# A change to a kernel

A Trainium2 kernel in Tile. Each change is traced through the code before it is run; then its result is given, and at the end why.

## The inputs

From the reference program:

~~~python
D_MODEL = 1024
BATCH = 1
SEQ = 1024
DEPTH = 2
DEC_BATCH = 1
DEC_SEQ = 32
PAST_LEN = 1024
CHUNK = 64
Q_BLOCK = 128
N_META = 16
RMS_EPS = 1e-6
NEG_INF = -1e30
HEAD_DIM = 64
GDN_HEADS = D_MODEL // 128
GDN_DK = 128
GDN_DV = 128
GDN_QKV = GDN_HEADS * (2 * GDN_DK + GDN_DV)
CONV_W = 4
SSM_WIDTH = D_MODEL // 2
SSM_GROUP = 16
SSM_GROUPS = SSM_WIDTH // SSM_GROUP
SSM_STATE = 64
FOX_HEADS = D_MODEL // 128
DIFF_HEADS = D_MODEL // 256
DIFF_V = 2 * HEAD_DIM
ROT_DIM = HEAD_DIM // 4
ROPE_THETA = 500000.0
FFN_HIDDEN = ((8 * D_MODEL + 3 * 256 - 1) // (3 * 256)) * 256
EVEN_PROJ_SIZES = (GDN_QKV, GDN_HEADS * GDN_DV, GDN_HEADS, GDN_HEADS, SSM_WIDTH)
EVEN_PROJ = sum(EVEN_PROJ_SIZES)
EVEN_MIX = GDN_HEADS * GDN_DV + SSM_WIDTH
ODD_PROJ_SIZES = (FOX_HEADS * HEAD_DIM,) * 3 + (FOX_HEADS,) + (2 * DIFF_HEADS * HEAD_DIM,) * 2 + (DIFF_HEADS * DIFF_V,)
ODD_PROJ = sum(ODD_PROJ_SIZES)
ODD_MIX = FOX_HEADS * HEAD_DIM + DIFF_HEADS * DIFF_V
~~~

The reference program's inputs, by name, type and shape:

~~~text
x_prompt: float32 [1, 1024, 1024]
x_sample: float32 [1, 32, 1024]
state_conv: float32 [1, 1, 3, 3072]
state_delta: float32 [1, 1, 8, 128, 128]
state_ssm_re: float32 [1, 1, 32, 64]
state_ssm_im: float32 [1, 1, 32, 64]
cache_fox_k: float32 [1, 1, 1024, 8, 64]
cache_fox_v: float32 [1, 1, 1024, 8, 64]
cache_fox_logf: float32 [1, 1, 1024, 8]
cache_diff_k: float32 [1, 1, 1024, 8, 64]
cache_diff_v: float32 [1, 1, 1024, 4, 128]
meta_tokens: float32 [16, 1024]
norm_mix: float32 [2, 1024]
norm_ffn: float32 [2, 1024]
norm_final: float32 [1024]
w_in_even: float32 [1, 1024, 4624]
w_out_even: float32 [1, 1536, 1024]
conv_w: float32 [1, 4, 3072]
gdn_a_log: float32 [1, 8]
gdn_dt_bias: float32 [1, 8]
gdn_out_norm: float32 [1, 128]
ssm_lambda_re: float32 [1, 32, 64]
ssm_lambda_im: float32 [1, 32, 64]
ssm_log_dt: float32 [1, 32]
ssm_b_re: float32 [1, 32, 64, 16]
ssm_b_im: float32 [1, 32, 64, 16]
ssm_c_re: float32 [1, 32, 16, 64]
ssm_c_im: float32 [1, 32, 16, 64]
ssm_d: float32 [1, 512]
ssm_glu_w: float32 [1, 512, 512]
ssm_glu_b: float32 [1, 512]
w_in_odd: float32 [1, 1024, 3080]
w_out_odd: float32 [1, 1024, 1024]
fox_f_bias: float32 [1, 8]
diff_lambda: float32 [1, 4, 64]
diff_out_norm: float32 [1, 128]
ffn_w1: float32 [2, 1024, 2816]
ffn_w3: float32 [2, 1024, 2816]
ffn_w2: float32 [2, 2816, 1024]
~~~

## The kernel

This version passes the check below. Parts that the changes do not touch are left out, as marked.

~~~python
import math
from contextlib import ExitStack
import numpy as np
import concourse.bacc as bacc, concourse.tile as tile, concourse.bass as bass
from concourse import mybir
F32 = mybir.dt.float32
F32R = mybir.dt.float32r
BF = mybir.dt.bfloat16
AF = mybir.ActivationFunctionType
OP = mybir.AluOpType
PSUM = bass.MemoryType.PSUM
T = 1072
CH = [(0, 360), (360, 720), (720, 1072)]
D = 1024
HID = 2816
SQ = 448
class Cx:
    pass
def tpool(tc, name, bufs=1, space=None, side=None):
    kw = {} if space is None else {"space": space}
    if side:
        kw["side"] = side
    return tc.tile_pool(name=name, bufs=bufs, reuse_waits="tile", **kw)
def f(ap):
    return ap.bitcast(F32)
def split(cx, src, h, l, scale=None, eng=None):
    nc = cx.nc
    if scale is None:
        nc.scalar.activation(h, src, AF.Copy)
        (eng or nc.vector).tensor_sub(l, src, f(h))
    else:
        nc.scalar.activation(h, src, AF.Copy, scale=scale)
        nc.vector.scalar_tensor_tensor(l, src, scale, f(h), op0=OP.mult, op1=OP.subtract)
def load_w(cx, src, n, pool=None, nm="", bufs=2, eng=None, sub=None):
# ... lines 35 to 40 left out
    raw = pool.tile([128, m], F32, name=nm + "wraw", bufs=bufs)
    (eng or nc.sync).dma_start(raw[:, :n], src)
    h = pool.tile([128, m], F32R, name=nm + "wh", bufs=bufs)
    l = pool.tile([128, m], F32R, name=nm + "wl", bufs=bufs)
    split(cx, raw[:, :n], h[:, :n], l[:, :n], eng=sub)
    return h, l
def load_wt(cx):
    return [cx.wp.tile([128, 1024], dt, name=n, bufs=2) for n, dt in (("wraw", F32), ("wh", F32R), ("wl", F32R))]
def mm3(cx, ps, w, mov, kt, M, c0, c1, start=True, stop=True):
    nc = cx.nc
    wh, wl = w
    for k in range(kt):
        a = wh[:, k * M:(k + 1) * M]
        b = wl[:, k * M:(k + 1) * M]
        h, l = mov[k]
        nc.tensor.matmul(ps, a, h[:, c0:c1], start=start and k == 0, stop=False)
        nc.tensor.matmul(ps, a, l[:, c0:c1], start=False, stop=False)
        nc.tensor.matmul(ps, b, h[:, c0:c1], start=False, stop=stop and k == kt - 1)
def norm_r(cx, acc, r, c0, c1, n=D, ps=None):
    nc = cx.nc
    p = cx.ps.tile([128, 512], F32, name="pm", bufs=cx.npm) if ps is None else ps
    accs = acc if isinstance(acc, list) else [acc]
    cuts = [(i, c, min(c + 128, c1)) for i, c in enumerate(range(c0, c1, 128))]
    q = p[:, 508:512]
    for i, a, b in cuts:
# ... lines 66 to 71 left out
    for i, a, b in cuts:
        nc.tensor.matmul(p[:, a - c0:b - c0], s[:b - a, i:i + 1].to_broadcast([b - a, 128]), cx.ident[:b - a, :b - a], start=True, stop=True)
    nc.scalar.activation(r[:, c0:c1], p[:, :c1 - c0], AF.Copy)
def sq_acc(cx, x, acc, k, c0, c1, eng=None):
    nc = cx.nc
    if k == 0:
        nc.scalar.activation(acc[:, c0:c1], x[:, c0:c1], AF.Square)
        return
    s = cx.sqt()[:, :c1 - c0]
    nc.scalar.activation(s, x[:, c0:c1], AF.Square)
    (eng or nc.gpsimd).tensor_add(acc[:, c0:c1], acc[:, c0:c1], s)
def open_psum(cx, first=True):
    if first:
        cx.pses = ExitStack()
        cx.pd = cx.pses.enter_context(tpool(cx.tc, "epm", space=PSUM))
    cx.psF = ExitStack()
    cx.ps = cx.psF.enter_context(tpool(cx.tc, "fps", space=PSUM))
    n = [0]
    def pmt():
        n[0] += 1
        return cx.ps.tile([128, 512], F32, name="pm", bufs=6) if n[0] % 4 else pm2(cx)
    cx.pmt = pmt
def pm2(cx):
    return cx.pd.tile([128, 512], F32, name="pm", bufs=2)
HN = T // 2
HC = HN // 2
PAIRS = (1, 2, 3, 0)
UNITS = (
# ... lines 100 to 102 left out
    [("us", n, 1) for n in ("T2", "T3", "T4")] + [("us", "T2", 2)] +
    [("u7", "T1", 1), ("u7", "T1", 2), ("u8", "T1", 3), ("u8", "T1", 0)] + [("u8", "B22", i) for i in PAIRS] +
    [("mv", n, 2) for n in ("T3", "T4")] + [("mv", "B11", i) for i in PAIRS] +
    [("mv", n, i) for i in (3, 0) for n in ("T2", "T3", "T4")] + [("mv", "B21", i) for i in PAIRS],
)
def open_fa(cx):
    cx.fA = ExitStack()
    pa = cx.fA.enter_context(tpool(cx.tc, "fa"))
    cx.slot = lambda nm, bufs, dt=F32: pa.tile([128, T], dt, name=nm, bufs=bufs)
def open_fb(cx, layer, more):
    cx.fB = ExitStack()
    pb = cx.fB.enter_context(tpool(cx.tc, "fb"))
    mk = dict(more, mv=lambda: cx.slot("mv", 16, F32R), ot=lambda: cx.slot("ot", 3, F32R),
              us=lambda: pb.tile([128, T], F32R, name="us", bufs=4 if layer else 9))
    kinds = [u[0] for u in UNITS[layer] if u[0] != "mv"]
    n = [0]
    def us():
        n[0] += 1
        return mk[kinds[(n[0] - 1) % 12]]()
    cx.us, cx.sab = us, lambda: pb.tile([128, T], F32, name="sab", bufs=4)
    B = {n: {} for n in ("B11", "B21", "B22", "T1", "T2", "T3", "T4")}
# ... lines 124 to 127 left out
def new_mov(cx):
    return [(cx.slot("mv", 16, F32R), cx.slot("mv", 16, F32R)) for k in range(8)]
def prep(cx, mov, gain, c0, c1):
    for k in range(8):
        split(cx, cx.X[k][:, c0:c1], mov[k][0][:, c0:c1], mov[k][1][:, c0:c1], scale=gain[:, k:k + 1])
def s_parts(cx, src, dst, scale=None, eng=None):
    split(cx, src, dst[:, :HN], dst[:, HN:], scale=scale, eng=eng)
# ... lines 135 to 147 left out
def s_block(cx, B, gain, nm):
    n0, n1 = slice(0, HN), slice(HN, T)
    h, n = {"B11": (0, n0), "B21": (4, n0), "T1": (0, None), "B22": (4, n1)}[nm]
    for i in PAIRS:
        x, g = cx.X[i + h], gain[:, i + h:i + h + 1]
        if n is None:
            d = cx.sab()[:, n0]
            cx.nc.vector.tensor_sub(d, x[:, n1], x[:, n0])
            s_parts(cx, d, B[nm][i], scale=g)
        else:
            s_parts(cx, x[:, n], B[nm][i], scale=g)
def s_all(cx, B, gain):
    s_early(cx, B, gain, 1)
    s_early(cx, B, gain, 2)
    s_block(cx, B, gain, "B11")
    s_early(cx, B, gain, 3)
    s_early(cx, B, gain, 0)
    for nm in ("B21", "T1", "B22"):
        s_block(cx, B, gain, nm)
def two(ap):
    return ap.rearrange("p (b n) -> p b n", b=2)
def quad(cx, raws, B, first, eng):
# ... lines 170 to 181 left out
    def product(w, nm, to):
        cx.nop += 1
        op = cx.wp.tile([128, 1024], F32R, name=("wh", "wl")[cx.nop % 2], bufs=2)
        split(cx, w, op[:, :512], op[:, 512:])
        new = to not in bank
        if new:
            bank[to] = cx.ps.tile([128, 1024], F32, name="pq", bufs=3)
# ... lines 189 to 210 left out
FG = [(4, 'mv'), (4, 'mv'), (6, 'us'), (5, 'mv'), (3, 'us')]
def ffn(cx, w1, w3, w2, B, chunks, done, out=None):
# ... lines 213 to 215 left out
    ud = cx.dp.tile([22, 128, T], F32, name="ud%d" % cx.nud)
    xk = cx.dp.tile([8, 128, T], F32, name="xk%d" % cx.nud)
# ... lines 218 to 221 left out
    with tpool(cx.tc, "sps", space=PSUM) as cx.ps:
        for t in range(0, 22, 2):
            wa = [cx.wp.tile([128, 1024], F32, name="wraw", bufs=2) for e in range(2)]
# ... lines 225 to 229 left out
            def gate(o, p):
                if t == 0:
                    for c in CH:
                        norm_r(cx, cx.acc, r, *c, ps=pm2(cx))
                v.tensor_mul(two(o), p, two(r[:, :HN]))
# ... lines 235 to 237 left out
            for o in (o1, o2):
                nc.scalar.activation(o, o, AF.Silu)
                g.tensor_mul(o, o, r)
            u1, u2 = quad(cx, wb, B, lambda o, p: v.tensor_mul(two(o), p, two(o1[:, :HN])), g if t else v)
            v.tensor_mul(u1[:, HN:], u1[:, HN:], o1[:, HN:])
            v.tensor_mul(u2, u2, o2)
            for e, u in enumerate((u1, u2)):
                nc.sync.dma_start(ud[t + e], u)
    cx.ps = None
    open_psum(cx, False)
    X = cx.X = cx.new_x()
    ht = 0
    for gi, (n, where) in enumerate(FG):
# ... lines 251 to 262 left out
        def w2m(m):
            return w2[m][:, ht * 128:(ht + n) * 128]
# ... lines 265 to 271 left out
        else:
            w = []
            for m in range(0, 8, 2):
                raw, h, l = ([cx.wp.tile([128, 1024], F32, name="wraw", bufs=2), cx.us(), cx.us()] if m < 6 else load_wt(cx))
# ... lines 276 to 290 left out
def setup(cx, tc, ctx):
    cx.tc, cx.nc = tc, tc.nc
    nc = tc.nc
    cx.cp = ctx.enter_context(tc.tile_pool(name="const", bufs=1))
    cx.wp = ctx.enter_context(tc.tile_pool(name="w", bufs=2))
    pass
    cx.ones = cx.cp.tile([128, 128], F32, name="ones")
    nc.vector.memset(cx.ones, 1.0)
    cx.eps = cx.cp.tile([128, 1], F32, name="eps")
    nc.vector.memset(cx.eps, 1e-6)
def setup2(cx, tc, ctx, I):
    nc = tc.nc
    cx.npm, cx.ngp = 4, 4
    cx.dp = ctx.enter_context(tc.tile_pool(name="dr", bufs=1, space=bass.MemoryType.DRAM))
    cx.ident = cx.cp.tile([128, 128], F32, name="ident")
    nc.gpsimd.dma_start(cx.ident, I['ident'])
    cx.gain = cx.cp.tile([128, 5, 8], F32, name="gain")
    nc.sync.dma_start(cx.gain, I['gains'])
    cx.accp = ctx.enter_context(tc.tile_pool(name="accp", bufs=1))
    cx.acc = cx.accp.tile([128, T], F32, name="acc")
    cx.xd = cx.dp.tile([8, 128, T], F32, name="xd")
    def open_x(side="right"):
        cx.xs = ExitStack()
        xp = cx.xs.enter_context(tpool(tc, "xp", 8, side=side))
        cx.cslot = lambda: xp.tile([128, T], F32, name="xslot", bufs=6)
        cx.sqt = lambda: xp.tile([128, SQ], F32, name="sq", bufs=2)
        cx.xraw = lambda: xp.tile([128, T], F32, name="xraw", bufs=2)
        cx.new_x = lambda: [cx.xraw() if k in (1, 5) else cx.cslot() for k in range(8)]
    cx.open_x = open_x
    cx.nud = cx.nop = 0
TG = 1104
GAP = 32
C0 = [0] + [80 + 128 * c for c in range(8)]
def cmul(eng, o, a, b, t, neg_im=False, alt=None):
    ar, ai = a
    br, bi = b
    alt = alt or eng
    alt.tensor_mul(t[1], ai, bi)
    eng.tensor_mul(t[0], ar, br)
    alt.tensor_mul(t[2], ai, br)
    eng.tensor_mul(o[1], ar, bi)
    eng.tensor_sub(o[0], t[0], t[1])
    if neg_im:
        eng.scalar_tensor_tensor(o[1], o[1], -1.0, t[2], op0=OP.mult, op1=OP.subtract)
    else:
        eng.tensor_add(o[1], o[1], t[2])
def softplus(cx, out, y, e, u):
    nc = cx.nc
    nc.scalar.activation(e, y, AF.Abs)
    nc.scalar.activation(e, e, AF.Exp, scale=-1.0)
    nc.vector.tensor_scalar_add(u, e, 1.0)
    nc.scalar.activation(out, u, AF.Ln)
    nc.vector.tensor_scalar(u, u, -1.0, 1e-30, op0=OP.add, op1=OP.max)
    nc.vector.reciprocal(u, u)
    nc.vector.tensor_mul(e, e, u)
    nc.vector.scalar_tensor_tensor(out, out, 1e-30, e, op0=OP.max, op1=OP.mult)
    nc.vector.scalar_tensor_tensor(out, y, 0.0, out, op0=OP.max, op1=OP.add)
def bc(ap, n):
    return ap.to_broadcast(list(ap.shape[:-1]) + [n]) if ap.shape[-1] == 1 else ap.unsqueeze(len(ap.shape)).to_broadcast(list(ap.shape) + [n])
def sincos(cx, tl, th, n):
    nc = cx.nc
    outs = []
    MAGIC = 12582912.0
# ... lines 354 to 358 left out
    for sh in (0.0, math.pi / 2):
        k, r = tl(n), tl(n)
        nc.vector.tensor_scalar(k, th, 1 / (2 * math.pi), sh / (2 * math.pi), op0=OP.mult, op1=OP.add)
        nc.vector.tensor_scalar_add(k, k, MAGIC)
# ... lines 363 to 366 left out
        if sh:
            nc.vector.tensor_scalar_add(r, r, sh)
        nc.vector.tensor_scalar(r, r, lim, -lim, op0=OP.min, op1=OP.max)
        nc.scalar.activation(r, r, AF.Sin)
        outs.append(r)
    return outs
SB = {'M': 1, 'D': 4, 'Y': 4, 'ys': 2, 'wU': 2}
NP = 4
class S5:
    def __init__(self, cx, I, O):
        self.cx, self.I, self.O = cx, I, O
        self.usc = cx.dp.tile([512, 8, 135], F32, name="usc")
        self.hsc = cx.dp.tile([16, 16, 2, 240], F32, name="hsc")
        self.ysc = cx.dp.tile([32, 16, 8, 135], F32, name="ysc")
    def wide(self, nm):
        return self.p.tile([128, 270 * NP], F32, name=nm, bufs=SB.get(nm, 1))
    def slot(self, nm):
        return self.p.tile([128, (144 if nm == "ca" else 270 if nm == "ys" else 136) * NP], F32, name="s" + nm, bufs=SB.get(nm, 2))
    def temps(self):
        return [self.p.tile([128, 576], F32, name="st", bufs=6) for x in range(3)]
    def params(self):
# ... lines 388 to 390 left out
        used = [0]
        def tl(*s):
            n = math.prod(s)
            t = cx.acc[:, used[0]:used[0] + n]
            used[0] += n
            if len(s) == 2:
                return t.rearrange("p (a b) -> p a b", a=s[0])
            return t if len(s) == 1 else t.rearrange("p (a b c) -> p a b c", a=s[0], b=s[1])
        prm = tl(5, 16)
        nc.gpsimd.dma_start(prm, I['s5p'])
        self.prm = prm
        lr, dt, mag, th = (tl(16) for i in range(4))
        li = prm[:, 1]
        v.tensor_scalar_min(lr, prm[:, 0], -1e-4)
# ... lines 405 to 407 left out
        v.tensor_mul(th, li, dt)
        sn, cs = sincos(cx, tl, th, 16)
        t = [tl(16) for i in range(3)]
        pw = tl(2, 16, 9)
        v.memset(pw[:, 0, :, 0:1], 1.0)
        v.memset(pw[:, 1, :, 0:1], 0.0)
        ar, ai = pw[:, 0, :, 1], pw[:, 1, :, 1]
        v.tensor_mul(ar, mag, cs)
        v.tensor_mul(ai, mag, sn)
        tt = tl(3, 16, 4)
        n = 1
        while n < 8:
            a = [pw[:, x, :, 1:1 + n] for x in range(2)]
            b = [pw[:, x, :, n:n + 1].to_broadcast([128, 16, n]) for x in range(2)]
            o = [pw[:, x, :, n + 1:2 * n + 1] for x in range(2)]
            cmul(v, o, a, b, [tt[:, x, :, :n] for x in range(3)])
            n *= 2
        self.pw = pw
        u = tl(2, 16)
        v.tensor_copy(u[:, 0], cs)
        v.tensor_copy(u[:, 1], sn)
        w = tl(2, 16)
        m8 = tl(16)
        v.tensor_mul(m8, mag, mag)
        v.tensor_mul(m8, m8, m8)
        v.tensor_mul(m8, m8, m8)
        for a, b in ((u, w), (w, u), (u, w)):
            cmul(v, [b[:, 0], b[:, 1]], [a[:, 0], a[:, 1]], [a[:, 0], a[:, 1]], t)
        v.tensor_mul(t[0], w[:, 0], w[:, 0])
        v.tensor_mul(t[1], w[:, 1], w[:, 1])
# ... lines 438 to 440 left out
        v.tensor_mul(w[:, 1], w[:, 1], t[0])
        self.u8, self.m8 = w, m8
        den, cc = tl(16), tl(2, 16)
        nr = tl(16)
        v.tensor_mul(t[0], lr, lr)
        v.tensor_mul(t[1], li, li)
# ... lines 447 to 458 left out
    def matrices(self):
        nc, p, cc = self.cx.nc, self.p, self.cc
        v = nc.vector
        def tl(nm, *s):
            return p.tile([128] + list(s), F32, name=nm)
        mats = tl("s5mat", 4, 16, 16)
        nc.gpsimd.dma_start(mats, self.I['s5m'])
        bb = tl("s5bb", 2, 16, 16)
        tb = [x[:, :256].rearrange("p (a b) -> p a b", a=16) for x in self.temps()]
        cmul(v, [bb[:, 0], bb[:, 1]], [cc[:, x].unsqueeze(2).to_broadcast([128, 16, 16]) for x in range(2)],
             [mats[:, 0], mats[:, 1]], tb)
        self.bb, self.cm = bb, mats
        bd = tl("s5bd", 2, 16, 32)
        v.memset(bd, 0.0)
        for x in range(2):
# ... lines 474 to 476 left out
    def powers(self, nm, M, ps, nd, neg):
        v = self.cx.nc.vector
        o = [self.slot(nm), self.slot(nm)]
        n = 4 * nd * 16
        f4 = lambda x, b: x[:, b * n:(b + 1) * n].rearrange("p (a d m) -> p a d m", a=4, d=nd)
        for b in range(NP // 4):
            t = self.temps()
            pb = slice(ps.start + 4 * b, ps.start + 4 * b + 4)
            A = [self.pw[:, x, pb, 0:nd].unsqueeze(3).to_broadcast([128, 4, nd, 16]) for x in range(2)]
            B = [M[:, x, pb].unsqueeze(2).to_broadcast([128, 4, nd, 16]) for x in range(2)]
            cmul(v, [f4(x, b) for x in o], A, B, [f4(x, 0) for x in t], neg_im=neg, alt=self.cx.nc.gpsimd)
        return o
    def tables(self, hf):
        cx, I = self.cx, self.I
        nc = cx.nc
        v, g = nc.vector, nc.gpsimd
        ps = slice(NP * hf, NP * hf + NP)
        ep = self.powers("Y", self.bb, ps, 8, False)
        P = [self.slot("P"), self.slot("P")]
        t = self.temps()
        Pv = [x.rearrange("p (a j) -> p a j", a=NP) for x in P]
        tv = [x[:, :NP * 64].rearrange("p (a j) -> p a j", a=NP) for x in t]
        v.memset(Pv[0][:, :, 5:6], 1.0)
        v.memset(Pv[1][:, :, 5:6], 0.0)
        for x in range(2):
            v.tensor_copy(Pv[x][:, :, 6:7], self.u8[:, x, ps].unsqueeze(2))
        n = 1
        while n < 130:
            m = min(n, 130 - n)
            a = [Pv[x][:, :, 6:6 + m] for x in range(2)]
            b = [Pv[x][:, :, 5 + n:6 + n].to_broadcast([128, NP, m]) for x in range(2)]
            o = [Pv[x][:, :, 6 + n:6 + n + m] for x in range(2)]
            cmul(v, o, a, b, [x[:, :, :m] for x in tv], alt=g if m > 16 else None)
            n += m
        for x in range(2):
            v.tensor_copy(Pv[x][:, :, 0:5], Pv[x][:, :, 5:10])
        M8 = self.slot("M")
        mv = M8.rearrange("p (a j) -> p a j", a=NP)
        g.tensor_copy(mv, self.m8[:, ps].unsqueeze(2).to_broadcast([128, NP, 136]))
        g.memset(mv[:, :, 0:1], 0.0)
        g.memset(mv[:, :, 5:6], 0.0)
        return ep, Pv, M8
    def tables2(self, hf):
        cx = self.cx
        pkt = self.pkt
        nc = cx.nc
        v, g = nc.vector, nc.gpsimd
        ps = slice(NP * hf, NP * hf + NP)
        ca = self.powers("ca", self.cm[:, 2:4], ps, 9, True)
        cav = [x.rearrange("p (a q) -> p a q", a=NP) for x in ca]
        dl = self.p.tile([32, NP, 16], F32, name="s5dl")
        v.tensor_mul(dl, self.dsk[:, ps].unsqueeze(2).to_broadcast([32, NP, 16]),
                     self.e16.unsqueeze(1).to_broadcast([32, NP, 16]))
        for b in range(NP // 4):
            hz = self.slot("ys")
            hv = hz[:32, :960].rearrange("p (a q) -> p a q", q=240)
            q0 = NP * hf + 4 * b
            v.memset(hv[:, :, 0:112], 0.0)
            hp = pkt()
# ... lines 536 to 543 left out
        T = self.wide("wT")
        Tv = T[:, :256 * NP].rearrange("p (a q) -> p a q", q=128)
        for st in range(8):
            d = 16 * (7 - st)
            nc.sync.dma_start(Tv[d:d + 16], self.hsc[:, ps, :, 112 - 16 * st:240 - 16 * st].rearrange("m a e q -> m (a e) q"))
        return cav, T
    def main(self, hf, tabs, tabs2):
# ... lines 551 to 553 left out
        pkt = self.pkt
        ep, Pv, M8 = tabs
        ps = slice(NP * hf, NP * hf + NP)
        US = self.wide("wU")
        uv = US.rearrange("p (g j) -> p g j", j=135)
        us3 = self.usc.rearrange("(g m) s j -> s m g j", m=16)
        for st in range(8):
            d = 16 * (7 - st)
            nc.sync.dma_start(uv[d:d + 16], us3[st, :, 2 * NP * hf:2 * NP * (hf + 1), :])
        D = [self.slot("D"), self.slot("D")]
        Dv = [x.rearrange("p (a j) -> p a j", a=NP) for x in D]
        for x in range(2):
            v.tensor_copy(Dv[x][:, :, 0:1], self.prm[:, 3 + x, ps].unsqueeze(2))
        for b in range(NP // 4):
            E = []
            for x in range(2):
# ... lines 570 to 572 left out
                e = self.p.tile([128, 512], F32, name="s5E", bufs=2)
                nc.scalar.activation(e, pt, AF.Copy)
                E.append(e)
            for q0 in (4 * b, 4 * b + 2):
                n = 2
                pp = []
                for x in range(2):
# ... lines 580 to 586 left out
                    pp.append(pt[:, :n * 135].rearrange("p (a j) -> p a j", a=n))
                c, sn = [Pv[x][:, q0:q0 + n, 1:136] for x in range(2)]
                Av, Bv = [t[:, :n * 135].rearrange("p (a j) -> p a j", a=n) for t in self.temps()[:2]]
                o = [Dv[x][:, q0:q0 + n, 1:136] for x in range(2)]
                v.tensor_mul(o[0], pp[0], c)
# ... lines 592 to 596 left out
        Y = [self.slot("Y"), self.slot("Y")]
        for x in range(2):
            v.tensor_tensor_scan(Y[x], M8, D[x], 0.0, op0=OP.mult, op1=OP.add)
        X = D
        Pf = [x.rearrange("p a j -> p (a j)") for x in Pv]
        for b in range(NP // 4):
            sl = slice(544 * b, 544 * b + 544)
            cmul(v, [X[0][:, sl], X[1][:, sl]], [Y[0][:, sl], Y[1][:, sl]], [x[:, sl] for x in Pf], [t[:, :544] for t in self.temps()], alt=g)
        Xv = Dv
        for x in range(2):
            for n, col in ((0, 135), (1, 4)):
                g.tensor_copy(self.sst[:, x, n, ps].unsqueeze(2), Xv[x][:, :, col:col + 1])
        cav, T = tabs2
        yd = self.ysc.rearrange("g m t j -> t m g j")
        for b in range(NP // 4):
            YS = self.slot("ys")
# ... lines 613 to 620 left out
            yv = YS[:, :1080].rearrange("p (g j) -> p g j", j=135)
            g0 = 2 * NP * hf + 8 * b
            for t in range(8):
                nc.scalar.dma_start(yd[t, :, g0:g0 + 8, :], yv[16 * t:16 * t + 16])
    def glu(self, mixd, pool):
        cx, I = self.cx, self.I
        nc = cx.nc
        def s(nm, bufs, dt=F32):
            return pool.tile([128, 1080], dt, name=nm, bufs=bufs)
# ... lines 630 to 652 left out
def even_layer(cx, ctx, I, O):
    nc, tc = cx.nc, cx.tc
    v, g, sc = nc.vector, nc.gpsimd, nc.scalar
    mixd = cx.dp.tile([12, 128, T], F32, name="mixd")
    qkvd = cx.dp.tile([24, 128, TG], F32, name="qkvd")
    zd = cx.dp.tile([8, 128, T], F32, name="zd")
    qkd = cx.dp.tile([8, 128, 1152], F32, name="qkd")
    invd = cx.dp.tile([8, 128, 1152], F32, name="invd")
    GR = [(0, 3), (3, 6), (6, 8)]
    def c3(x):
        return x[:, :1152].rearrange("p (c i) -> p c i", c=9)
    BK = [(0, 4), (4, 8), (8, 9)]
    with ExitStack() as es:
# ... lines 666 to 671 left out
        def gpt():
            return pb.tile([128, 512], F32, name="gp", bufs=4)
        def pkt():
            return pb.tile([128, 512], F32, name="pk", bufs=2)
        def pkt5():
            turn[0] += 1
            i = turn[0] % 6
            return gpt() if i < 4 else pkt()
        first = [pkt, gpt, pkt, gpt]
        def pmt():
            return first.pop()() if first else pm2(cx)
        def const(nm, key, shape, eng=nc.gpsimd):
            t = pool.tile(shape, F32, name=nm)
            eng.dma_start(t, I[key])
            return t
# ... lines 687 to 691 left out
        cst = pool.tile([128, 24, 6], F32, name="cst")
        with ExitStack() as esA:
# ... lines 694 to 697 left out
            def s0t(nm, bufs):
                return s0.tile([128, TG], F32, name=nm, bufs=bufs)
# ... lines 700 to 703 left out
            s5.sst = pool.tile([128, 2, 2, 16], F32, name="s5st")
            mov = [(mp.tile([128, T], F32R, name="mv"), mp.tile([128, T], F32R, name="mv")) for k in range(8)]
            accs = [s0t("acc", 2) for i in range(2)]
            xin = [s0t("xin", 8) for k in range(8)]
            r = cv.tile([128, T], F32, name="er", bufs=1)
# ... lines 709 to 728 left out
            def dense(src, M, evict):
                w = src if isinstance(src, tuple) else load_w(cx, src, 8 * M, sub=wsub[0])
                for c0, c1 in CH:
                    full = pmt()
                    pt = full[:M, :c1 - c0]
                    mm3(cx, pt, w, mov, 8, M, c0, c1)
                    if c1 == T and late:
                        late.pop(0)(full[:, 400:409])
                    evict(pt, c0, c1)
            late = []
            wsub = [None]
            def s5_input():
                for m in range(4):
                    u = cv.tile([128, TG], F32, name="cy", bufs=cx.ncy)
                    uv = u[:, :1080].rearrange("p (s j) -> p s j", s=8)
                    g.memset(uv[:, :, 4:5], 0.0)
                    def ev(pt, c0, c1):
                        for a, b in ((c0, min(c1, 32)), (max(c0, 32), c1)):
                            if a >= b:
                                continue
                            j0, j1 = a // 8 + (a >= 32), b // 8 + (b > 32)
                            v.tensor_mul(uv[:, :, j0:j1], pt[:, a - c0:b - c0].rearrange("p (j s) -> p s j", s=8),
                                         r[:, a:b].rearrange("p (j s) -> p s j", s=8))
                    dense(I['wie'][m], 128, ev)
                    g.dma_start(s5.usc[m * 128:(m + 1) * 128].rearrange("c s j -> c (s j)"), u[:, :1080])
            gcd = cx.dp.tile([8, TG], F32, name="gcd")
            ba = s0t("ga", 4)
            g.memset(ba[:40], 0.0)
            def ev(pt, c0, c1):
                for a, b in ((c0, min(c1, 32)), (max(c0, 32), c1)):
                    if a < b:
                        o = GAP * (a >= 32)
                        v.tensor_mul(ba[:40, a + o:b + o], pt[:, a - c0:b - c0], r[:40, a:b])
# ... lines 762 to 766 left out
            ea = pool.tile([40, 1], F32, name="ea")
# ... lines 768 to 778 left out
            stats = pool.tile([128, 9, 40], F32, name="stats")
# ... lines 780 to 783 left out
            egt = pool.tile([128, 9, 8], F32, name="egt")
            sc.activation(egt, stats[:, :, 32:40], AF.Exp)
            sm_all = pool.tile([128, 8, 8, 9], F32, name="gsm")
            smalls = [(sm_all[:, :, h], pool.tile([128, 10], F32, name="egl", bufs=8)) for h in range(8)]
            def tok_tile(i, tile_i):
                pre = cv.tile([128, TG + 3], F32, name="pre", bufs=2)
                g.tensor_copy(pre[:, 0:3], cstate[:, i])
                g.memset(pre[:, 35:67], 0.0)
                def ev(pt, c0, c1):
                    for a, b in ((c0, min(c1, 32)), (max(c0, 32), c1)):
                        if a < b:
                            o = 3 + GAP * (a >= 32)
                            v.tensor_mul(pre[:, a + o:b + o], pt[:, a - c0:b - c0], r[:, a:b])
# ... lines 797 to 799 left out
                y = cv.tile([128, TG], F32, name="cy", bufs=cx.ncy)
# ... lines 801 to 808 left out
                    def norms(st):
                        for c in range(9):
                            nc.tensor.matmul(st[:, c:c + 1], pre[:, C0[c]:C0[c] + 128], cx.ones[:, 0:1], start=True, stop=True)
                        v.tensor_copy(sm[:, n], st)
                    late.append(norms)
                return y
            def qkv(n, h):
                sc.dma_start(qkvd[8 * n + h], tok_tile(8 * n + h, 4 + 4 * h + n))
            def zgate(h):
                z = cv.tile([128, TG], F32, name="cy", bufs=cx.ncy)
                def ev(pt, c0, c1):
                    v.tensor_mul(z[:, c0:c1], pt, r[:, c0:c1])
                dense(I['wie'][4 + 4 * h + 3], 128, ev)
                sc.activation(z[:, :T], z[:, :T], AF.Silu)
                sc.dma_start(zd[h], z[:, :T])
            def pre_head(h, nd):
                k, q, gcr = s1t("kq", 3), s1t("kq", 3), s1t("gcr", 2)
                nc.sync.dma_start(k[:, :TG], qkvd[8 + h])
                nc.sync.dma_start(q[:, :TG], qkvd[h])
                nc.sync.dma_start(gcr[:, :TG], gcd[h:h + 1].to_broadcast([128, TG]))
                sm, egl = smalls[h]
                nk, nq, rk, rq = sm[:, 0], sm[:, 1], sm[:, 2], sm[:, 3]
# ... lines 831 to 837 left out
                DT = s1t("N", 4)
                Dv = c3(DT)
                for c in range(9):
                    v.scalar_tensor_tensor(Dv[:, c], gcr[:, C0[c]:C0[c] + 128], gct[:, c:c + 1], mneg[:, int(c > 0)],
                                           op0=OP.subtract, op1=OP.min)
                sc.activation(kds, kds, AF.Exp)
                sc.activation(DT, DT, AF.Exp)
# ... lines 845 to 851 left out
                for c in range(0, 9, 2):
                    p = pkt()
                    for d in range(c, min(c + 2, 9)):
                        ks = k[:, C0[d]:C0[d] + 128]
                        o = (d - c) * 256
                        nc.tensor.matmul(p[:, o:o + 128], ks, ks, start=True, stop=True)
                        nc.tensor.matmul(p[:, o + 128:o + 256], ks, q[:, C0[d]:C0[d] + 128], start=True, stop=True)
                    for d in range(c, min(c + 2, 9)):
                        o = (d - c) * 256
                        v.scalar_tensor_tensor(qv[:, d], p[:, o + 128:o + 256], rk[:, d:d + 1], Dv[:, d], op0=OP.mult, op1=OP.mult)
# ... lines 862 to 870 left out
            def substitute(nd, xd, n):
                NB, XB = (st1.tile([128, 1024], F32, name=nm, bufs=1)[:n] for nm in ("NB", "XB"))
                TB = st1.tile([128, 256], F32, name="TB", bufs=2)
# ... lines 874 to 878 left out
                for j in range(31):
                    m = 31 - j
                    t = TB[:n, :m * (j + 1)].rearrange("p (i a) -> p i a", i=m)
                    g.tensor_mul(t, nbv[:, j, j + 1:32].unsqueeze(2).to_broadcast([n, m, j + 1]),
                                 xbv[:, j:j + 1, 0:j + 1].to_broadcast([n, m, j + 1]))
                    g.tensor_sub(xbv[:, j + 1:32, 0:j + 1], xbv[:, j + 1:32, 0:j + 1], t)
                nc.sync.dma_start(xd.rearrange("h c b i a -> (h c b) (i a)"), XB)
            def inverse(h, Nv, xd):
                X = c3(s1t("iv", 4))
# ... lines 888 to 890 left out
                ZT = s1t("iv", 4)
# ... lines 892 to 895 left out
                for c in R4:
# ... lines 897 to 900 left out
                    ms[c] = st1.tile([128, 512], F32, name="ms", bufs=3)
                    sc.activation(ms[c], p, AF.Copy)
                for c in R4:
                    p = gpt()
                    for d in range(2):
                        M, MT = ms[c][:, d * 256:d * 256 + 128], ms[c][:, d * 256 + 128:d * 256 + 256]
                        nc.tensor.matmul(p[:, d * 128:d * 128 + 128], MT, M, start=True, stop=True)
                        nc.tensor.matmul(p[:, 256 + d * 128:256 + d * 128 + 128], M, Zv[:, c + d], start=True, stop=True)
                    m2[c] = st1.tile([128, 256], F32, name="m2", bufs=3)
# ... lines 910 to 920 left out
            def group(n):
                a, b = GR[n]
                while late:
                    late.pop(0)(pkt()[:, :9])
                for i in range(2):
                    sc.activation(sm_all[:, i, a:b], sm_all[:, i, a:b], AF.Sqrt, bias=cx.eps)
                    v.reciprocal(sm_all[:, 2 + i, a:b], sm_all[:, i, a:b])
                nd = cx.dp.tile([b - a, 9, 4, 32, 32], F32, name="ndr%d" % n)
                xd = cx.dp.tile([b - a, 9, 4, 32, 32], F32, name="xdr%d" % n)
                return nd, xd, [pre_head(h, nd[h - a]) for h in range(a, b)]
            def group2(n, st):
                nd, xd, N = st
                a, b = GR[n]
                substitute(nd, xd, 36 * (b - a))
            def group3(n, st):
                nd, xd, N = st
                a, b = GR[n]
                for h in range(a, b):
                    inverse(h, N[h - a], xd[h - a])
# ... lines 940 to 942 left out
            def s1t(nm, bufs):
                return st1.tile([128, 1152], F32, name=nm, bufs=bufs)
            G = {}
# ... lines 946 to 956 left out
            with ExitStack() as es5:
                s5.p = es5.enter_context(tpool(tc, "s5"))
                s5.pkt = pkt5
                s5.matrices()
                for hf in range(16 // NP):
                    s5.main(hf, s5.tables(hf), s5.tables2(hf))
                g.dma_start(O['ssm'], s5.sst)
# ... lines 964 to 971 left out
        ps = es.enter_context(tpool(tc, "bps", space=PSUM))
        def rct(p):
            return ps.tile([128, 512], F32, name="rc" + p, bufs=2)
        s5.pmt = lambda: pm2(cx)
        with ExitStack() as esG:
            s5.glu(mixd, esG.enter_context(tpool(tc, "glu", side="right")))
# ... lines 978 to 980 left out
        def gpt():
            return ps.tile([128, 512], F32, name="bg", bufs=2)
        def bslot(nm, bufs):
            return bp.tile([128, 1152], F32, name=nm, bufs=bufs)
        def recur(h):
            sm, egl = smalls[h]
            nk, nq, rk, rq, Pm, kds = (sm[:, i] for i in (0, 1, 2, 3, 4, 6))
            P = "ab"[h % 2]
# ... lines 989 to 998 left out
            for a, b in BK:
# ... lines 1000 to 1003 left out
                for c in range(a, b):
                    sc.activation(c3(ke)[:, c], pv[:, c - a], AF.Copy, scale=egt[:, c, h:h + 1])
                v.tensor_mul(c3(kd)[:, a:b], pv, kds[:, a:b].unsqueeze(2).to_broadcast([128, b - a, 128]))
                p = gpt()
                for c in range(a, b):
# ... lines 1009 to 1018 left out
            q0 = bp.tile([128, 128], F32, name="q0" + P)
# ... lines 1020 to 1023 left out
            ss = bp.tile([128, 9], F32, name="oss" + P)
            S = None
            Ss = bp.tile([128, 128], F32, name="Ss", bufs=2)
            nc.sync.dma_start(Ss, I['sdelta'][h])
            for c in range(9):
# ... lines 1029 to 1035 left out
                vn = bp.tile([128, 128], F32, name="vn" + P, bufs=2)
                v.tensor_scalar_mul(vn, p, Pm[:, c:c + 1])
                p2 = bank[:, 128:256]
                Sn = bp.tile([128, 128], F32, name="S" + P, bufs=3)
                if c == 0:
# ... lines 1041 to 1045 left out
                    Sn = bp.tile([128, 128], F32, name="S" + P, bufs=3)
# ... lines 1047 to 1057 left out
                jk = bp.tile([128, 128], F32, name="jk" + P)
                sc.activation(jk, ov[:, c], AF.Square, accum_out=ss[:, c:c + 1])
                S = Sn
# ... lines 1061 to 1080 left out
            z = xp.tile([128, T], F32, name="zr")
# ... lines 1082 to 1089 left out
        def load_mix(k, tiles):
            raw, h, l = tiles()
            nc.sync.dma_start(raw, mixd[k])
            split(cx, raw, h, l)
            return h, l
        def rtiles():
            return [xp.tile([128, T], d, name="r" + n, bufs=b) for n, d, b in (("raw", F32, 1), ("h", F32R, 4), ("l", F32R, 4))]
        def ltiles():
            return cx.slot("ot", 3), cx.slot("mv", 16, F32R), cx.slot("mv", 16, F32R)
# ... lines 1099 to 1112 left out
        for m in range(5):
            out_part([m], [(mvs, 0)], lambda: cx.pd.tile([128, 512], F32, name="pm", bufs=2), False)
# ... lines 1115 to 1122 left out
LP = 1040
NPD = 6
ORD = [1, 5, 2, 6, 3, 7, 0, 4]
LAM_INIT = 0.8 - 0.6 * math.exp(-0.3)
def cumsum(cx, tp, x, rows, nb, bs, out):
# ... lines 1128 to 1130 left out
    one = tp.tile([8, 1056], F32, name="cs1", bufs=1)
# ... lines 1132 to 1134 left out
    tot = tp.tile([8, 64], F32, name="cs2", bufs=1)
    off = tp.tile([8, 64], F32, name="cs3", bufs=1)
# ... lines 1137 to 1142 left out
def odd_layer(cx, mov, I, O):
# ... lines 1144 to 1146 left out
    qs = {n: dp.tile([8, 64, T], F32, name="dr" + n) for n in ("qf", "kf", "qd", "kd")}
    vs = {n: dp.tile([4, 128, T], F32, name="dr" + n) for n in ("vf", "vd")}
    cA = {n: dp.tile([128, T], F32, name="drA" + n) for n in ("qd", "kd")}
    cB = {n: dp.tile([128, T], F32, name="drB" + n) for n in ("qd", "kd")}
    bp = dp.tile([8, LP], F32, name="drbp")
    bsm = dp.tile([8, 1056], F32, name="drbs")
    mixd = dp.tile([8, 128, T], F32, name="mixo")
# ... lines 1154 to 1158 left out
    with cx.fA:
        r = cx.acc
        cx.xs.close()
        def dense(src, M, out, scale=None, norm=False):
            w = load_w(cx, src, 8 * M)
            for c0, c1 in CH:
                pt = cx.pmt()[:M, :c1 - c0]
                mm3(cx, pt, w, mov, 8, M, c0, c1)
                if norm:
                    norm_r(cx, cx.acc, r, c0, c1, ps=cx.pmt())
                if scale is None:
                    v.tensor_mul(out[:, c0:c1], pt, r[:M, c0:c1])
                else:
                    v.scalar_tensor_tensor(out[:, c0:c1], pt, scale, r[:M, c0:c1], op0=OP.mult, op1=OP.mult)
        def out_t():
            return cx.slot("ot", 3)
# ... lines 1175 to 1196 left out
        def rope(nm):
            A = cx.slot("r", 1)
            nc.sync.dma_start(A, cA[nm])
            B = out_t()
            nc.sync.dma_start(B, cB[nm])
            C = out_t()
            nc.sync.dma_start(C, I['rope'][0])
            v.tensor_mul(A, A, C)
            S = out_t()
# ... lines 1206 to 1212 left out
        with ExitStack() as es1:
# ... lines 1214 to 1216 left out
            fb = tp.tile([8, 1], F32, name="fb")
            g.dma_start(fb, I['ffb'])
            f, a, b, c = (tp.tile([8, 1080], F32, name="f%d" % i) for i in range(4))
            dense(I['wf'], 8, f[:, :T], norm=True)
            cx.pmt = lambda: cx.ps.tile([128, 512], F32, name="pm", bufs=6)
# ... lines 1222 to 1234 left out
            def finish(t, src):
                m = tp.tile([128, 32], F32, name="smx", bufs=2)
                v.tensor_copy(m, src)
                g.dma_start(mixd[t][:, 0:32], m)
# ... lines 1239 to 1246 left out
        cx.ps = esP.enter_context(tpool(tc, "aps", space=PSUM))
# ... lines 1248 to 1250 left out
        def pmt():
            turn.append(0)
            if len(turn) % 2 or cx.ntr2:
                return cx.ps.tile([128, 512], F32, name="pm", bufs=1)
            return cx.pS.tile([128, 512], F32, name="pm2", bufs=1)
        cx.pmt = pmt
        at = Attention(cx, esF.enter_context(tpool(tc, "at", side="right")), I, qs, vs, bp, bsm, mixd)
        wd = at.wd = dp.tile([4, 18, 128], F32, name="drw")
# ... lines 1259 to 1267 left out
    xd2 = dp.tile([8, 128, T], F32, name="xd2")
# ... lines 1269 to 1271 left out
    m7p, m7 = m7, [m7.tile([128, T], F32R, name="u7", bufs=2) for e in range(2)]
    def out_w(m, k0, k1):
        return load_w(cx, I['woo'][m][:, 128 * k0:128 * k1], 128 * (k1 - k0))
    with ExitStack() as es:
        hi = es.enter_context(tpool(tc, "at3", side="right"))
        cx.pS = es.enter_context(tpool(tc, "apsd", space=PSUM, side="right"))
        def parts(k, slots):
            raw = hi.tile([128, T], F32, name="oraw", bufs=2)
            nc.sync.dma_start(raw, mixd[k])
            if k < 4:
                w = hi.tile([128, T], F32, name="oraw", bufs=2)[:, :LP]
                for e in range(2):
                    src = wd[k].rearrange("(e i) p -> e (i p)", e=2)[e:e + 1, :LP]
                    nc.sync.dma_start(w[64 * e:64 * e + 64], src.to_broadcast([64, LP]))
                g.tensor_mul(raw[:, 32:], raw[:, 32:], w)
            h, l = (slots(n) for n in "hl")
            split(cx, raw, h, l)
            return h, l
        def beside():
            mix = [parts(k, lambda n: hi.tile([128, T], F32R, name="mx" + n, bufs=4)) for k in range(4)]
            yield
            for m in ORD:
                x = hi.tile([128, T], F32, name="oraw", bufs=2)
# ... lines 1295 to 1309 left out
        more = {n: (lambda p=p, n=n, b=b: p.tile([128, T], F32R, name=n, bufs=b)) for p, n, b in ((m7p, "u7", 2), (m8, "u8", 6))}
# ... lines 1311 to 1324 left out
    B = open_fb(cx, 1, more)
    s_all(cx, B, cx.gain[:, 3])
    return esM, B
QF = [(128 * i, 128) for i in range(8)] + [(1024, 16)]
QD = [(0, 16)] + [(16 + 128 * i, 128) for i in range(8)]
# ... lines 1330 to 1344 left out
LO = ("identb", "lo", "mkb", "dg", "dl", "lam", "opair", "araw", "aQ", "aKh", "aKl", "V", "mixt", "mxd", "smd", "zero")
class Attention:
    def __init__(self, cx, pool, I, qs, vs, bp, bsm, mixd, hi=None):
        self.hi = hi or pool
        self.cx, self.pool, self.I, self.qs, self.vs, self.bp, self.bsm, self.mixd = cx, pool, I, qs, vs, bp, bsm, mixd
        self.ev = 0
        self.nmix = 2
    def masks(self):
        nc = self.cx.nc
        self.identb = self.t([128, 128], "identb", 1, BF)
        nc.vector.tensor_copy(self.identb, self.cx.ident)
        mkf = self.t([128, 384 if self.QT is QF else 256], "lo", 1)[:, :256].rearrange("p (a q) -> p a q", a=2)
        nc.gpsimd.dma_start(mkf, self.I['amask'])
        self.mkb = self.t([128, 2, 128], "mkb", 1, BF)
        nc.vector.tensor_copy(self.mkb, mkf)
    def t(self, shape, nm, bufs, dt=F32):
        return (self.pool if nm in LO else self.hi).tile(shape, dt, name=nm, bufs=bufs)
    def trt(self):
        self.tn = getattr(self, "tn", 0) + 1
        if self.cx.ntr2 and self.tn % (2 + self.cx.ntr2) >= 2:
            return self.cx.pS.tile([128, 512], F32, name="trS", bufs=self.cx.ntr2)
        return self.cx.ps.tile([128, 512], F32, name="tr", bufs=2)
    def pot(self):
        return self.cx.ps.tile([128, 512], F32, name="po", bufs=1)
    def load_v(self, nm):
        nc = self.cx.nc
        V = self.t([128, 9, 512], "V", 1)
        nc.gpsimd.memset(V[:, 8], 0.0)
        for t in range(4):
            raw = self.t([128, T], "mixt", self.nmix)
            nc.sync.dma_start(raw, self.vs[nm][t])
            put_v(self.cx, V, raw, t, self.trt)
        return V
    def load_map(self, qd, kd, m, bufs):
        nc = self.cx.nc
        q = self.t([128, T], "araw", 1)[:, :LP]
        Q, Kh, Kl = (self.t([128, LP], n, bufs, F32R) for n in ("aQ", "aKh", "aKl"))
        for e in range(2):
            nc.sync.dma_start(q[64 * e:64 * e + 64], qd[m][:, 32:T])
            nc.sync.dma_start(f(Kl[64 * e:64 * e + 64]), kd[m][:, 32:T])
        nc.scalar.activation(Q, q, AF.Copy)
        nc.gpsimd.tensor_sub(Q[64:128], q[64:128], f(Q[64:128]))
        nc.scalar.activation(Kh, f(Kl), AF.Copy)
        nc.gpsimd.tensor_sub(Kl, f(Kl), f(Kh))
        return Q, Kh, Kl
    def score(self, pt, mp, i, mask, k0, n):
        nc = self.cx.nc
        Q, Kh, Kl = mp
        q0, nq = self.QT[i]
        lhs = Q[:, q0:q0 + nq]
        a, b = max(q0, k0), k0 + n
        nc.tensor.matmul(pt, lhs, Kh[:, k0:k0 + n], start=True, stop=False)
        if a < b:
            nc.tensor.matmul(pt[:, a - k0:b - k0], self.identb[:nq, :nq], self.mkb[:nq, mask, a - q0:b - q0], start=False, stop=False)
        nc.tensor.matmul(pt, lhs, Kl[:, k0:k0 + n], start=False, stop=True)
    def transposed(self, P, nq, L, p_of, tag, bufs):
# ... lines 1401 to 1403 left out
        for a in range(0, nk, 4):
# ... lines 1405 to 1408 left out
            PT = self.t([128, 4, 128], tag, bufs)
# ... lines 1410 to 1417 left out
    def ptile(self, bufs):
        return self.t([128, LP if self.QT is QF else 1152], "P", bufs)
    def pad(self, P, nq, L):
        Lr = (L + 127) // 128 * 128
        if Lr > L:
            self.cx.nc.gpsimd.memset(P[:nq, L:Lr], 0.0)
# ... lines 1424 to 1442 left out
    def sample(self, kind, gi, finish, pst):
# ... lines 1444 to 1448 left out
        for e in range(2):
            pr = 2 * gi + e
            K = self.t([128, 1056], "sK", 2)
            nc.sync.dma_start(K[:, :1024], I['ckT'][kind, pr])
            nc.sync.dma_start(K[:, 1024:1056], qs[kn][2 * pr:2 * pr + 2].rearrange("h d t -> (h d) t")[:, 0:32])
            Q = self.t([128, 64], "sQ", 2)
# ... lines 1455 to 1466 left out
        P = self.t([128, 1152], "sP", 1) if kind == 0 else self.ptile(NPD)
        sm = self.t([128, 6], "sms", 2)
        nm, sums, w = sm[:, 0:1], sm[:, 3:4], sm[:, 4:5]
        for n, (k0, k1) in enumerate(((0, 512), (512, 1024), (1024, 1056))):
            S = pst()[:, :k1 - k0]
# ... lines 1472 to 1492 left out
        PT = self.transposed(P, 128, 1056, pst, "sPT" if kind == 0 else "PT", 3 if kind == 0 else 4)
# ... lines 1494 to 1519 left out
    def fox_v(self, t):
# ... lines 1521 to 1524 left out
        V = self.t([128, 9, 2, 128], "VS", 2, F32R)
# ... lines 1526 to 1533 left out
    def fox(self, nS):
# ... lines 1535 to 1539 left out
        for hp in range(4):
            for e in range(2):
# ... lines 1542 to 1545 left out
                if e == 0:
                    V = self.fox_v(hp)
# ... lines 1548 to 1550 left out
                for i0 in range(0, 9, 3):
                    P = []
# ... lines 1553 to 1582 left out
    def exp_rows(self, mp, i, mask, bias, nm, sums, nP, nS):
        nc = self.cx.nc
        q0, nq = self.QT[i]
        L = q0 + nq
        P = self.ptile(nP)
        for k0 in range(0, L, 512):
            n = min(512, L - k0)
            S = self.cx.pS.tile([128, 512], F32, name="S", bufs=nS)[:nq, :n]
# ... lines 1591 to 1595 left out
    def diff(self, last, nS, beside):
# ... lines 1597 to 1615 left out
        V = None
        od = self.t([128, 4, 32], "od", 1)
        for h in range(4):
            if h > 1:
                self.sample(1, h - 2, lambda t, src: v.tensor_copy(od[:, t], src),
                            lambda: cx.ps.tile([128, 512], F32, name="pm", bufs=cx.npm))
# ... lines 1622 to 1625 left out
            if V is None:
                V = self.load_v("vd")
# ... lines 1628 to 1630 left out
            for i in range(9):
# ... lines 1632 to 1634 left out
                L = q0 + nq
# ... lines 1636 to 1645 left out
                PT = self.transposed(P1, nq, L, self.trt, "PT", 4)
# ... lines 1647 to 1668 left out
    def sample_out(self, od, dg, last):
# ... lines 1670 to 1675 left out
        p = cx.ps.tile([128, 512], F32, name="pm", bufs=cx.npm)[:, :128]
# ... lines 1677 to 1684 left out
def tiles(W):
    K, N = W.shape
    return np.ascontiguousarray(W.reshape(K // 128, 128, N // 128, 128).transpose(2, 1, 0, 3).reshape(N // 128, 128, K))
def cols(W):
    K, M = W.shape
    return np.ascontiguousarray(W.reshape(K // 128, 128, M).transpose(1, 0, 2).reshape(128, -1))
def pairs(a):
    s = a.shape[2:]
    a = a.reshape(16, 2, 64, *s)
    return np.moveaxis(a, 0, 2).reshape(128, 16, *s)
def pack(i):
    A = np.ascontiguousarray
# ... lines 1697 to 1699 left out
    W = i['w_in_even'][0]
# ... lines 1701 to 1726 left out
    a['e16'] = np.tile(np.eye(16, dtype=np.float32), (2, 1))
# ... lines 1728 to 1741 left out
def pack_odd(i, a):
    A = np.ascontiguousarray
    W = i['w_in_odd'][0]
# ... lines 1745 to 1753 left out
    a['rope'] = np.stack([np.tile(np.concatenate([c, c]), (8, 1)), np.tile(np.concatenate([-s, s]), (8, 1))]).astype(np.float32)
# ... lines 1755 to 1763 left out
CHF = [(0, 448), (448, 816), (816, T)]
OUTS = {
# ... lines 1766 to 1768 left out
def program(tc, I, O):
    with ExitStack() as ctx:
# ... lines 1771 to 1776 left out
        B = open_fb(cx, 0, {})
        s_all(cx, B, cx.gain[:, 2])
        mov = []
        def to_odd(c0, c1):
            if not mov:
                mov.extend(new_mov(cx))
            prep(cx, mov, cx.gain[:, 1], c0, c1)
# ... lines 1784 to 1786 left out
        def final(c0, c1):
            if not r:
                r.append(cx.slot("mv", 16))
            norm_r(cx, cx.acc, r[0], c0, c1, ps=cx.pmt())
            for k in range(8):
                x, g, rc = cx.X[k][:, c0:c1], cx.gain[:, 4, k:k + 1], r[0][:, c0:c1]
                if 0 < c0 and (k >= 5 or c1 < T):
                    nc.scalar.activation(x, x, AF.Copy, scale=g)
                    nc.gpsimd.tensor_mul(x, x, rc)
                else:
                    nc.vector.scalar_tensor_tensor(x, x, g, rc, op0=OP.mult, op1=OP.mult)
                (nc.sync, nc.scalar)[k % 2].dma_start(O['y'][k][:, c0:c1], x)
# ... lines 1799 to 1801 left out
def kernel(**inputs):
    from concourse.bass_utils import run_bass_kernel_spmd
    inputs = {k: np.asarray(v) for k, v in inputs.items()}
    arrays = pack_odd(inputs, pack(inputs))
    nc = bacc.Bacc("TRN2", target_bir_lowering=False, num_devices=1)
    I = {n: nc.dram_tensor(f"in_{n}_dram", a.shape, mybir.dt.from_np(a.dtype), kind="ExternalInput").ap()
         for n, a in arrays.items()}
    O = {n: nc.dram_tensor(f"out_{n}_dram", s, F32, kind="ExternalOutput").ap() for n, s in OUTS.items()}
    with tile.TileContext(nc, schedule_with_timeline_sim=True) as tc:
        program(tc, I, O)
    res = run_bass_kernel_spmd(nc, [{f"in_{n}_dram": a for n, a in arrays.items()}], core_ids=[0]).results[0]
    return unpack({n: np.asarray(res[f"out_{n}_dram"]) for n in OUTS})
def unpack(o):
    A = np.ascontiguousarray
    y = o['y'].reshape(1024, T).T
    cv = o['conv'].transpose(2, 1, 0).reshape(6, 3072)
    s = o['ssm'].reshape(2, 64, 2, 2, 16).transpose(2, 3, 4, 0, 1).reshape(2, 2, 1, 1, 32, 64)
    out = [A(y[48:])[None], A(y[:32])[None], A(cv[:3])[None, None], A(cv[3:])[None, None],
           A(o['delta'][0])[None, None], A(o['delta'][1])[None, None],
           A(s[0, 0]), A(s[0, 1]), A(s[1, 0]), A(s[1, 1])]
    for n, sh in (('foxk', (8, 64)), ('foxv', (8, 64)), ('logf', (8,)), ('diffk', (8, 64)), ('diffv', (4, 128))):
        t = A(o[n].reshape(-1, T).T)
        out += [t[32:].reshape(1, 1, 1040, *sh), t[:32].reshape(1, 1, 32, *sh)]
    return tuple(out)
~~~

## The check

Each version is built for the chip and then run in the instruction-level simulator with its race detector on. The run must end, and the outputs must be finite and agree with the reference within bounds. A version can fail by a data race, a semaphore race, a deadlock, NaN or inf, wrong values, a read of memory that it has not written, or a refusal by the build. The simulator fills memory that was never written with NaN and refuses most reads of bytes that still belong to an earlier tile. Tile gives a tile its slot at its first write; tiles of one tag take their slots in the order in which the code first writes them, while other ready work may be reordered; a deadlock over slots is found when the kernel is built. The race detector takes semaphore waits and drains, with what follows from them, as order. Queue order serves between TensorE's matmuls and transposes, except in the row-tile case below; on another engine it does not order a compute instruction's write after an earlier compute instruction's read, whatever the distance. It also counts as data races, when nothing orders them, two engines on one PSUM bank and 32-partition quadrant, reads included; two matmuls from different row tiles of one tiling mode into one bank and quadrant; and two Pool instructions in which different Q7 cores both read or both write the same 16 partitions, the cores being counted from each operand's start partition. A wait on an engine's compute instruction covers its earlier compute instructions. Most reads of SBUF or PSUM bytes last written under another tensor's name are refused, padding included.

## Change 1, to the kernel above

~~~diff
--- before.py
+++ after.py
@@ -372,6 +372,7 @@
     return outs
 SB = {'M': 1, 'D': 4, 'Y': 4, 'ys': 2, 'wU': 2}
 NP = 4
+PL, PH = 26, 5
 class S5:
     def __init__(self, cx, I, O):
         self.cx, self.I, self.O = cx, I, O
@@ -474,6 +475,22 @@
             v.tensor_copy(bd[0:64, x, :, 0:16], bb[0:64, x])
             v.tensor_copy(bd[64:128, x, :, 16:32], bb[64:128, x])
         self.bd = bd
+        self.lo, self.hi = lo, hi = tl("s5lo", 2, 16, PL), tl("s5hi", 2, 16, PH + 1)
+        tv = [x[:, :256].rearrange("p (a k) -> p a k", a=16) for x in self.temps()]
+        for x in (lo, hi):
+            v.memset(x[:, 0, :, 0:1], 1.0)
+            v.memset(x[:, 1, :, 0:1], 0.0)
+        v.tensor_copy(lo[:, :, :, 1], self.u8)
+        def grow(y, n, end):
+            while n + 1 < end:
+                m = min(n, end - 1 - n)
+                cmul(v, [y[:, x, :, n + 1:n + 1 + m] for x in range(2)], [y[:, x, :, 1:1 + m] for x in range(2)],
+                     [y[:, x, :, n:n + 1].to_broadcast([128, 16, m]) for x in range(2)], [x[:, :, :m] for x in tv])
+                n += m
+        grow(lo, 1, PL)
+        cmul(v, [hi[:, x, :, 1:2] for x in range(2)], [lo[:, x, :, 1:2] for x in range(2)],
+             [lo[:, x, :, PL - 1:PL] for x in range(2)], [x[:, :, :1] for x in tv])
+        grow(hi, 1, PH + 1)
     def powers(self, nm, M, ps, nd, neg):
         v = self.cx.nc.vector
         o = [self.slot(nm), self.slot(nm)]
@@ -495,19 +512,14 @@
         P = [self.slot("P"), self.slot("P")]
         t = self.temps()
         Pv = [x.rearrange("p (a j) -> p a j", a=NP) for x in P]
-        tv = [x[:, :NP * 64].rearrange("p (a j) -> p a j", a=NP) for x in t]
-        v.memset(Pv[0][:, :, 5:6], 1.0)
-        v.memset(Pv[1][:, :, 5:6], 0.0)
+        tv = [x[:, :NP * 136].rearrange("p (a j) -> p a j", a=NP) for x in t]
+        f4 = lambda x: x.rearrange("p a (i k) -> p a i k", k=PL)
+        cmul(v, [f4(Pv[x][:, :, 5:135]) for x in range(2)],
+             [self.hi[:, x, ps, 0:PH].unsqueeze(3).to_broadcast([128, NP, PH, PL]) for x in range(2)],
+             [self.lo[:, x, ps].unsqueeze(2).to_broadcast([128, NP, PH, PL]) for x in range(2)],
+             [f4(x[:, :, :130]) for x in tv])
         for x in range(2):
-            v.tensor_copy(Pv[x][:, :, 6:7], self.u8[:, x, ps].unsqueeze(2))
-        n = 1
-        while n < 130:
-            m = min(n, 130 - n)
-            a = [Pv[x][:, :, 6:6 + m] for x in range(2)]
-            b = [Pv[x][:, :, 5 + n:6 + n].to_broadcast([128, NP, m]) for x in range(2)]
-            o = [Pv[x][:, :, 6 + n:6 + n + m] for x in range(2)]
-            cmul(v, o, a, b, [x[:, :, :m] for x in tv], alt=g if m > 16 else None)
-            n += m
+            v.tensor_copy(Pv[x][:, :, 135:136], self.hi[:, x, ps, PH:PH + 1])
         for x in range(2):
             v.tensor_copy(Pv[x][:, :, 0:5], Pv[x][:, :, 5:10])
         M8 = self.slot("M")
~~~

### Trace

1. Hunks in the diff's order.
 - A module line `PL, PH = 26, 5`.
 - At the end of `matrices`: two tiles from pool `s5`, `s5lo` [128,2,16,26] and `s5hi` [128,2,16,6], default bufs; three more `st` temporaries; two memsets per tile, a copy from `self.u8`, and vector `cmul`s through `grow`.
 - In `tables`: the memsets of column 5, the copies into column 6 and the doubling loop are removed. One `cmul` over columns 5 to 134, as a 5 by 26 product of `hi` and `lo`, replaces them, and column 135 is copied from `hi`. `tv` widens from 64 to 136 per group. `alt=g` disappears from this part. No PSUM bank, DMA or explicit semaphore is touched.

2. Python binding. `self.lo, self.hi = lo, hi = tl(...), tl(...)` evaluates one tuple and unpacks it into both target lists, left to right. The method-local `tl(nm, *s)` gives `[128] + list(s)`. `v` is `nc.vector` in `matrices`, and `cmul` is at module level. `grow` closes over `tv`, and each comprehension has its own `x`, so the loop's `x` does no harm. The binding is sound.

3. Does `lo` hold the powers 0 to 25? Column 0 is 1+0i from the memsets, and column 1 is `self.u8` by `v.tensor_copy(lo[:, :, :, 1], self.u8)`, both sides [128,2,16]. `grow(lo, 1, 26)` then runs as follows.
 - n=1: m=min(1,24)=1, column 2 = column 1 times column 1.
 - n=2: m=2, columns 3 and 4 = columns 1 and 2 times column 2.
 - n=4: m=4, columns 5 to 8.
 - n=8: m=8, columns 9 to 16.
 - n=16: m=min(16,9)=9, columns 17 to 25 = columns 1 to 9 times column 16.
 - n=25: 26<26 is false, and the loop stops.
 Every column is filled with its own exponent.

4. Does `hi` hold the powers of u8^26? Column 0 is 1. The single `cmul` writes column 1 = lo[1] times lo[25], that is u8^26. `grow(hi, 1, 6)`: n=1, m=1 gives column 2; n=2, m=min(2,3)=2 gives columns 3 and 4; n=4, m=min(4,1)=1 gives column 5 from columns 1 and 4; n=5 stops. Column 5 is u8^130. Both tiles are written in full under their own names.

5. Can `cmul` spoil its inputs? It writes `o[1]` before `o[0]` and takes the products from `ar, ai, br, bi`. In `grow` the outputs start at n+1, while the inputs end at m≤n and at n. The `hi` seed reads only `lo`. There is no overlap between an output and an input, so in-place destruction is excluded.

6. Temporaries of `grow`. `tv` is `x[:, :256]` seen as [128,16,16]; the largest m is 9, inside 16. The 256 elements fit the 576 of an `st` tile. Each read slice was written by the same `cmul` call at the same width, so no stale NaN is read.

7. Is the product in `tables` the same table as before? Old columns: column 5 was 1, column 6 was u8, and the loop wrote 6+n to 5+n+m up to column 135, hence u8^(j-5). New: `f4(Pv[x][:, :, 5:135])` splits 130 columns as i=5, k=26. Column 5+26i+k takes hi[i] times lo[k] = u8^(26i+k). First: i=0,k=0 gives column 5 = 1. Middle: i=2,k=7 gives column 64 = u8^59. Last: i=4,k=25 gives column 134 = u8^129. Then column 135 = hi[5] = u8^130. Values coincide apart from rounding, and the multiplication depth stays at about eight, so accuracy offers no complaint.

8. Column coverage for later reads: `main` reads the slice 1:136 and the flat `Pf`, all 136 per group. Columns 0 to 4 come from `v.tensor_copy(Pv[x][:, :, 0:5], Pv[x][:, :, 5:10])`, which follows the product in program order; 5 to 134 and 135 are done above. Nothing stays unwritten.

9. Shapes and operand legality. `self.hi[:, x, ps, 0:PH].unsqueeze(3)` is [128,4,5,1] broadcast to [128,4,5,26]; `self.lo[:, x, ps].unsqueeze(2)` is [128,4,1,26] broadcast likewise. The temporaries: 4*136=544 of 576, sliced to 130, then split 5 by 26. Each operand has three free dims; the Trainium skill lists a three 3-D pattern layout for a Vector instruction with two tensors. `powers` shows that the builder's three-free-dim form with a zero step is used: `pw` with strides 9, 1, 0 cannot be merged when nd=8. All are fp32 in SBUF starting at partition 0, so the skill's different-quadrant hang condition on two SBUF inputs is not met.

10. Is `self.u8` still alive in `matrices`? It is a view of `cx.acc` made in `params`, which is partly left out. `matrices` already reads `cc` from there, and the old code read `u8` later, in `tables`; `tables` still reads `self.m8` from the same storage. The read moves earlier, after `params` sets `self.u8, self.m8 = w, m8`, since `cc` is made after them and `matrices` uses it. No writer is lost.

11. Ordering. All the added arithmetic sits on Vector. The skill says that a same-engine read after a write needs a semaphore even there; Tile inserts it from the access history of the tiles, including overlapping slices of `tv`. The removed `alt=g` branches carried no hand-written waits. GpSimd's later `M8` writes use another tile. A lost wait has no place to occur.

12. Could slots deadlock? In `tables` the first writes now go `t[1]`, `t[0]`, `t[2]`, then `Pv[1]`, `Pv[0]`, where earlier P was first. For hf+1, `t` can hold three of six `st` slots while P waits for the two P tiles of hf. Those are freed by the last `cmul` of `main(hf)`, whose own `st` temporaries were first written earlier in code order, thus already served. P's new inner order needs two slots, and both come free from that same call. Nothing that frees P waits on a later tile, so there is no cycle. In `matrices`, the first temporaries of `bb` plus three of `tv` make six, and both sets finish there.

13. Space. `s5lo` takes 2*16*26*4=3328 bytes and `s5hi` 768, together 4096 per partition. The pools open around `es5` are partly left out, so the total cannot be formed; this remains an open risk of a build refusal without any line showing it.

14. Weighing. No fault shows in indices, widths, order or initialisation. The riskiest new access is the product into `Pv` columns 5 to 134 reading `lo` and `hi`; the memsets, the `u8` copy, the seed of `hi`, `grow(lo, 1, PL)` and `grow(hi, 1, PH + 1)` together fill all that it reads, and the copy to column 135 completes the table. The remaining doubt is the 4 KiB of growth. The forecast is that the version passes.

Verdict before the run: it passes the check (chance of passing: 88 in 100).

### Result

The version passed the check. It also gave the right result on a Trainium2 chip.

## Why change 1 passed

A near version read memory that it had not written, or went out of bounds:

~~~text
RuntimeError: Attempt to read data for sbuf tensor sP_4220 (id: 308) accessed memory that's potentially conflicting with
  - N_2566 (line 954, 
~~~

From that version to this one:

~~~diff
--- before.py
+++ after.py
@@ -476,5 +476,5 @@
             v.tensor_copy(bd[64:128, x, :, 16:32], bb[64:128, x])
         self.bd = bd
-        self.lo, self.hi = lo, hi = tl("s5lo", 2, 16, PL), tl("s5hi", 2, 16, PH)
+        self.lo, self.hi = lo, hi = tl("s5lo", 2, 16, PL), tl("s5hi", 2, 16, PH + 1)
         tv = [x[:, :256].rearrange("p (a k) -> p a k", a=16) for x in self.temps()]
         for x in (lo, hi):
@@ -491,5 +491,5 @@
         cmul(v, [hi[:, x, :, 1:2] for x in range(2)], [lo[:, x, :, 1:2] for x in range(2)],
              [lo[:, x, :, PL - 1:PL] for x in range(2)], [x[:, :, :1] for x in tv])
-        grow(hi, 1, PH)
+        grow(hi, 1, PH + 1)
     def powers(self, nm, M, ps, nd, neg):
         v = self.cx.nc.vector
@@ -516,7 +516,9 @@
         f4 = lambda x: x.rearrange("p a (i k) -> p a i k", k=PL)
         cmul(v, [f4(Pv[x][:, :, 5:135]) for x in range(2)],
-             [self.hi[:, x, ps].unsqueeze(3).to_broadcast([128, NP, PH, PL]) for x in range(2)],
+             [self.hi[:, x, ps, 0:PH].unsqueeze(3).to_broadcast([128, NP, PH, PL]) for x in range(2)],
              [self.lo[:, x, ps].unsqueeze(2).to_broadcast([128, NP, PH, PL]) for x in range(2)],
              [f4(x[:, :, :130]) for x in tv])
+        for x in range(2):
+            v.tensor_copy(Pv[x][:, :, 135:136], self.hi[:, x, ps, PH:PH + 1])
         for x in range(2):
             v.tensor_copy(Pv[x][:, :, 0:5], Pv[x][:, :, 5:10])
~~~

The easiest place to break is column 135 of each `P` table. The product fills `Pv[x][:, :, 5:135]`, which is 5 × 26 = 130 columns, but `main` reads `Pv[x][:, q0:q0 + n, 1:136]` and, through `Pf`, all 136 columns. What keeps this right is `v.tensor_copy(Pv[x][:, :, 135:136], self.hi[:, x, ps, PH:PH + 1])`. It needs a sixth `hi` column, which the width `PH + 1` and `grow(hi, 1, PH + 1)` supply: u8 to the 130th.

The near version had `PH` columns in `hi` and no such copy, so column 135 had no writer. The message names `sP_4220`, matching `self.slot("P")` with `name="s" + nm` (`Attention.sample` also names a tile `sP`, but no line that differs touches it), and bytes of `N_2566`, matching the `s1t("N", 4)` tiles used earlier in the even layer. The reading instruction is not printed. Likely it is the first product with `c` in `main`, since the copy into columns 0 to 4 reads only 5 to 9. The old doubling loop reached column 135 with its last trip: n=128, m=2, columns 134 and 135.

The rule comes from the check and the message: most reads of bytes still belonging to an earlier tile are refused.

The trace in hindsight. Steps 7 and 8 decided it: the product ends at column 134, column 135 takes `hi[5]`, and `main` reads to 135. Recounted, `lo` grows with m = 1, 2, 4, 8, 9 to column 25, and `hi` with m = 1, 2, 1 to column 5; the space growth is 3328 + 768 = 4096 bytes. The pass settles the space doubt of step 13, whose total rested on left-out pool lines, and the slot order of step 12, both at the build. Step 10 leaned on the partly left-out `params`; the pass bears out its reading of `u8`. The correct chip result is reported separately from the simulator pass.

To carry over. When a table filled by a running loop is replaced by an outer product of two factors, compare the product's last column with the widest slice that any later instruction reads, and find the writer of each column left over.
